# A change to a kernel

A Trainium2 kernel in Tile for eight cores. Each change is traced through the code before it is run; then its result is given, and at the end why.

## The inputs

From the reference program:

~~~python
D_MODEL = 2048
BATCH = 1
SEQ = 256
DEPTH = 1
CHUNK = 64
EPS = 1e-6
M_WIDTH = D_MODEL // 2
M_HEADS = 4
M_HEAD_DIM = M_WIDTH // M_HEADS
CONV_WIDTH = 4
S_WIDTH = D_MODEL // 4
S_GROUP = 16
S_GROUPS = S_WIDTH // S_GROUP
S_STATE = 64
STEP_MIN = 1e-3
STEP_MAX = 1e-1
N_BRANCH = 2
IN_COLS = 2 * M_WIDTH + S_WIDTH + N_BRANCH * D_MODEL
FFN_HIDDEN = ((-(-8 * D_MODEL // 3) + 255) // 256) * 256
kernel_name = 'hybrid_mlstm_s5_gated_block'
_first_inputs = setup_float32
_narrow_inputs = setup_float32
~~~

The reference program's inputs, by name, type and shape, before any split over the cores:

~~~text
x: bfloat16 [1, 256, 2048]
norm_mix_g: bfloat16 [1, 2048]
w_in: bfloat16 [1, 2048, 6656]
conv_w: bfloat16 [1, 4, 1024]
conv_b: bfloat16 [1, 1024]
w_q: bfloat16 [1, 4, 256, 256]
w_k: bfloat16 [1, 4, 256, 256]
w_v: bfloat16 [1, 4, 256, 256]
w_if: bfloat16 [1, 3072, 8]
b_if: bfloat16 [1, 8]
mh_norm_g: bfloat16 [1, 1024]
skip: bfloat16 [1, 1024]
w_up_m: bfloat16 [1, 1024, 2048]
s5_a_re: bfloat16 [1, 32, 64]
s5_a_im: bfloat16 [1, 32, 64]
s5_log_step: bfloat16 [1, 32]
s5_b_re: bfloat16 [1, 32, 64, 16]
s5_b_im: bfloat16 [1, 32, 64, 16]
s5_c_re: bfloat16 [1, 32, 16, 64]
s5_c_im: bfloat16 [1, 32, 16, 64]
s5_d: bfloat16 [1, 512]
w_glu: bfloat16 [1, 512, 512]
b_glu: bfloat16 [1, 512]
w_up_s: bfloat16 [1, 512, 2048]
b_gate: bfloat16 [1, 4096]
w_out: bfloat16 [1, 2048, 2048]
norm_ffn_g: bfloat16 [1, 2048]
w_ffn_gate: bfloat16 [1, 2048, 5632]
w_ffn_up: bfloat16 [1, 2048, 5632]
w_ffn_down: bfloat16 [1, 5632, 2048]
norm_final_g: bfloat16 [2048]
~~~

## The kernel

This version passes the check below. Parts that the changes do not touch are left out, as marked.

~~~python
import math
import numpy as np
import ml_dtypes
import concourse.bass as bass
from concourse import mybir
BF = mybir.dt.bfloat16
F32 = mybir.dt.float32
AF = mybir.ActivationFunctionType
OP = mybir.AluOpType
ALL8 = ("core_a", "core_b", "hbm")
HEAD = ("core_a", "core_b")
EPS = 1e-6
MAGIC = 12582912.0
def input_shard_spec():
    return {
        "conv_w": (None, None, HEAD),
        "conv_b": (None, HEAD),
        "w_q": (None, HEAD, None, None),
        "w_k": (None, HEAD, None, None),
        "w_v": (None, HEAD, None, None),
        "mh_norm_g": (None, ALL8),
        "skip": (None, ALL8),
# ... lines 23 to 38 left out
def _consts():
# ... lines 40 to 53 left out
        for tt in range(2):
            selres[pp, tt, r % 2, tt * 64 + 4 * q + r // 2] = 1
    selg = np.zeros((128, 128))
    for fc in range(4):
        selg[fc, fc::4] = 1
    mask0 = np.where(p[:, None] <= np.arange(256)[None, :], 1.0, 0.0)
    mask1 = np.where(p[:, None] <= np.arange(128)[None, :], 1.0, 0.0)
    cb = np.concatenate([ident, -ident, ones, maskc.reshape(128, 256), mask0, mask1,
                         wide, selres.reshape(128, 512), selg], axis=1)
    iota = np.broadcast_to(np.arange(256, dtype=np.float64), (128, 256))
    sel2 = (p[:, None] // 4 == p[None, :] // 4).astype(np.float64)
    cf = np.concatenate([iota, sel2], axis=1)
    pc = np.zeros((8, 128, 258))
    for c in range(8):
        h = c // 2
        for r in range(8):
            pc[c, r * 8 + h, 0:128] = 1
            pc[c, r * 8 + 4 + h, 128:256] = 1
        pc[c, :, 256 + c % 2] = 0.5
    return cb.astype(ml_dtypes.bfloat16), cf.astype(np.float32), pc.astype(np.float32)
def kernel(tc, ins, outs):
    nc = tc.nc
    out = outs[0]
    V, S, G, T, SP = nc.vector, nc.scalar, nc.gpsimd, nc.tensor, nc.sync
    ncb, ncf, npc = _consts()
    dcb = nc.inline_tensor(ncb, name="cb_tab")
    dcf = nc.inline_tensor(ncf, name="cf_tab")
    dpc = nc.inline_tensor(npc, name="pc_tab")
    pid = SP.partition_id()
    par = pid % 2
    hd = pid // 2
    pair = (V.partition_id() // 2) * 2
    SYNC = mybir.DependencyInfo(mybir.DependencyClass.Sync, mybir.DependencyReason.DATA)
    with (
        tc.sbuf_pool(name="sb", bufs=1) as pool,
        tc.sbuf_pool(name="ra", bufs=1) as pra,
        tc.sbuf_pool(name="rb", bufs=1) as prb_,
        tc.sbuf_pool(name="rc", bufs=1) as prc,
        tc.sbuf_pool(name="tmp", bufs=2) as tmp,
        tc.psum_pool(name="ps", bufs=8) as psp,
    ):
        places = {
            "xs": (pra, 0), "wx": (pra, 8), "xT": (pra, 16), "wg0": (pra, 24), "wg1": (pra, 32), "wop": (pra, 40), "wu": (pra, 44),
            "bu": (pra, 0), "y1": (pra, 2), "y2": (pra, 4), "zz": (pra, 6),
            "lf": (pra, 8), "Fc": (pra, 9), "av": (pra, 10), "Mx": (pra, 11), "e2": (pra, 12), "zt": (pra, 13), "om": (pra, 14), "skx": (pra, 15),
            "wfd0": (pra, 0), "wfd1": (pra, 4), "wfd2": (pra, 8), "wfd3": (pra, 12), "wfd4": (pra, 16), "wfd5": (pra, 20),
            "wf1": (pra, 24),
            "jk0": (prb_, 12), "jk1": (prb_, 14), "jk2": (prb_, 16), "jk3": (prb_, 18), "jk4": (prb_, 4), "jk5": (prb_, 6),
            "wglu": (prb_, 0), "wum": (prb_, 8), "wout": (prb_, 12),
            "hT": (prb_, 12), "db0": (prb_, 0), "db1": (prb_, 2), "db2": (prb_, 4), "db3": (prb_, 6), "gf": (prb_, 8), "jkf": (prb_, 10),
            "ph": (prc, 0), "gt0": (prc, 0), "gt1": (prc, 2), "scm": (prb_, 4), "qa": (prb_, 6), "rd": (prc, 2),
        }
        def sb(shape, dt, name):
            if name in places:
                p, o = places[name]
                return p.tile(shape, dt, name=name, tag=name, offset=o * 1024)
            return pool.tile(shape, dt, name=name)
        def tp(shape, dt, tag):
            return tmp.tile(shape, dt, name=tag, tag=tag)
        cnt = [0]
        def ps(shape, dt=F32):
            cnt[0] += 1
            return psp.tile(shape, dt, name="ps%d" % cnt[0], tag="b")
        def ld(out, in_, eng=None, after=None):
            d = (eng or SP).dma_start(out=out, in_=in_)
            if after is not None:
                tc.add_manual_dep(d.ins, after.ins.name, SYNC, reason="order of loads")
            return d
        with tc.manual_schedule():
            rG = sb([64, 256], F32, "rG")
            rS = sb([64, 8, 256], BF, "rS")
            rM = sb([128, 8, 256], BF, "rM")
            rMg = [sb([128, 8, 256], BF, "rMg%d" % j) for j in range(2)]
# ... lines 127 to 129 left out
            rD = [sb([128, 2, 512], BF, "rD%d" % j) for j in range(4)]
            rO = sb([128, 8, 512], BF, "rO")
            xs = sb([128, 2, 2048], BF, "xs")
            xv = ins["x"][0].rearrange("(tt p) d -> p tt d", p=128)
            cb = sb([128, 1920], BF, "cb")
            cf = sb([128, 384], F32, "cf")
            pc = sb([128, 258], F32, "pc")
            gmix = sb([128, 16], BF, "gmix")
            prA = sb([10, 128], BF, "prA")
# ... lines 139 to 145 left out
            W = ins["w_in"][0].rearrange("(p k) c -> p k c", k=16)
            wx = sb([128, 16, 128], BF, "wx")
            wu = sb([128, 16, 64], BF, "wu")
            wop = sb([128, 16, 128], BF, "wop")
            wg = [sb([128, 16, 256], BF, "wg%d" % b) for b in range(2)]
            xT = sb([128, 16, 256], BF, "xT")
            for tt in range(2):
# ... lines 153 to 182 left out
            WIF = ins["w_if"][0]
# ... lines 184 to 194 left out
            ld(s5d[:], ins["s5_d"][0].rearrange("(p o) -> p o", o=1))
            ld(pc[:], dpc[bass.ds(pid, 1), :, :].rearrange("o p f -> (o p) f"))
            ld(wop[:], W[:, :, bass.ds(1024 + pid * 128, 128)])
            def load_gate(b, i, after=None):
                return ld(wg[b][:, 8 * i:8 * i + 8, :], W[:, 8 * i:8 * i + 8, bass.ds(2560 + b * 2048 + pid * 256, 256)], after=after)
            load_gate(1, 0)
            wglu = sb([128, 4, 512], BF, "wglu")
# ... lines 202 to 215 left out
            cc_cm = tc.collective(replica_groups=[list(range(8))],
                                  shared_outs=[t[:] for t in (rG, rS, rM, *rMg, *rX, rQ, rR, *rD, rO)], sems=17)
            with cc_cm as cc:
                sems = iter(cc.sems)
                def exch(dst, src, dst_tile, **kw):
                    sem = next(sems)
                    inc = cc.remote_dma_broadcast_einops(dst, src, remote_sem=sem, **kw)
                    cc.wait_inc(sem, inc, acquire=[dst_tile[:]])
                epst = sb([128, 1], F32, "epst")
                hpi = sb([128, 1], F32, "hpi")
                zero = sb([128, 1], F32, "zero")
                onec = sb([128, 1], F32, "onec")
                lne = sb([128, 1], F32, "lne")
                ones8 = sb([8, 128], F32, "ones8")
                wz = sb([128, 512], BF, "wz")
                xm = sb([128, 2, 260], BF, "xm")
                V.memset(wz[:], 0.0)
                for t, v in ((epst, EPS), (hpi, math.pi / 2), (zero, 0.0), (onec, 1.0), (lne, math.log(EPS)), (ones8, 1.0)):
                    V.memset(t[:], v)
                V.memset(xm[:, :, 0:4], 0.0)
                def warm(n):
                    pw_ = ps([128, 512])
                    for _ in range(n):
                        T.matmul(pw_[:, 0:256], lhsT=wz[:, 0:128], rhs=wz[:, 0:256], start=True, stop=True)
                warm(22)
                pcA = sb([128, 14], F32, "pcA")
                pcAb = sb([128, 8], BF, "pcAb")
# ... lines 243 to 263 left out
                def sumsq(eng, tt, slot, o, n):
                    jk = sb([128, 1024], BF, "jk%d" % jkn[0])
                    jkn[0] += 1
                    xa = xs[:, tt, o:o + n]
                    if eng is S:
                        S.activation(jk[:, 0:n], xa, AF.Square, accum_out=ss[:, tt, slot:slot + 1])
                    else:
                        V.scalar_tensor_tensor(out=jk[:, 0:n], in0=xa, scalar=1.0, in1=xa, op0=OP.mult, op1=OP.mult, accum_out=ss[:, tt, slot:slot + 1])
                def radd(tt):
                    V.tensor_reduce(out=sst[:, tt:tt + 1], in_=ss[:, tt, :], axis=mybir.AxisListType.X, op=OP.add)
                def rnorm(tt):
                    S.activation(r1[:, tt:tt + 1], sst[:, tt:tt + 1], AF.Ln, scale=1.0 / 2048, bias=epst[:])
                    S.activation(r1[:, tt:tt + 1], r1[:, tt:tt + 1], AF.Exp, scale=-0.5)
                def mkdg(tt):
                    V.tensor_scalar(out=dg[:, tt, :], in0=ident, scalar1=r1[:, tt:tt + 1], scalar2=None, op0=OP.mult)
                xsv = xs[:].rearrange("p tt (q k) -> p tt k q", k=16)
                ptb = {}
                def xpose(tt, b):
                    pt = ps([128, 4, 128])
                    for kk in range(4):
                        T.matmul(pt[:, kk, :], lhsT=xsv[:, tt, 4 * b + kk, :], rhs=dg[:, tt, :], start=True, stop=True)
                    ptb[tt, b] = pt
                def evac_dve(tt, b):
                    V.tensor_tensor(out=xT[:, 4 * b:4 * b + 4, tt * 128:tt * 128 + 128], in0=ptb[tt, b][:],
                                    in1=gmf[:, 4 * b:4 * b + 4].unsqueeze(2).to_broadcast([128, 4, 128]), op=OP.mult)
                def evac_act(tt, b):
                    for kk in range(4):
                        k = 4 * b + kk
                        S.activation(xT[:, k, tt * 128:tt * 128 + 128], ptb[tt, b][:, kk, :], AF.Copy, scale=gmf[:, k:k + 1])
                sumsq(S, 0, 0, 0, 1024)
                sumsq(S, 0, 1, 1024, 512)
# ... lines 295 to 299 left out
                sumsq(S, 1, 1, 512, 1024)
                S.activation(step[:], ls[:], AF.Exp)
                sumsq(V, 1, 2, 1536, 512)
                for b in range(4):
# ... lines 304 to 339 left out
                V.reciprocal(l2[:], l2[:])
                def proj(dst, w, c0, cn, ks=range(16)):
                    for k in ks:
                        T.matmul(dst, lhsT=w[:, k, c0:c0 + cn], rhs=xT[:, k, :], start=(k == 0), stop=(k == 15))
# ... lines 344 to 353 left out
                S.activation(c1[:], rd[:, :, 1], AF.Sin, scale=-6.283185, bias=hpi[:])
                S.activation(sn[:], ph[:], AF.Sin, scale=6.283185)
                S.activation(cs[:], rd[:], AF.Sin, scale=-6.283185, bias=hpi[:])
                S.activation(uT[:], pu[:], AF.Copy)
                abr = sb([128, 2], F32, "abr")
# ... lines 359 to 364 left out
                V.tensor_tensor(out=abr[:], in0=mag[:], in1=c1[:], op=OP.mult)
                V.tensor_scalar(out=abr[:], in0=abr[:], scalar1=-1.0, scalar2=None, op0=OP.add)
                V.tensor_tensor(out=t1[:], in0=abi[:], in1=aim, op=OP.mult)
                V.tensor_tensor(out=cfi[:], in0=abi[:], in1=are, op=OP.mult)
                V.tensor_tensor(out=cfr[:], in0=abr[:], in1=are, op=OP.mult)
                V.tensor_tensor(out=t2[:], in0=abr[:], in1=aim, op=OP.mult)
                V.tensor_tensor(out=cfr[:], in0=cfr[:], in1=t1[:], op=OP.add)
                V.tensor_tensor(out=cfi[:], in0=cfi[:], in1=t2[:], op=OP.subtract)
                V.tensor_tensor(out=cfr[:], in0=cfr[:], in1=l2[:], op=OP.mult)
# ... lines 374 to 381 left out
                V.tensor_tensor(out=bb[:, :, 0, :], in0=bb[:, :, 0, :], in1=u1[:, :, 0, :], op=OP.subtract)
                V.tensor_tensor(out=bb[:, :, 1, :], in0=bb[:, :, 1, :], in1=u1[:, :, 1, :], op=OP.add)
                Z = sb([128, 2, 2, 64], BF, "Z")
                sC2 = sb([64, 2, 2, 64], BF, "sC2")
                G.tensor_copy(sC2[:], sC[:].unsqueeze(2).to_broadcast([64, 2, 2, 64]))
                for j in range(2):
                    V.tensor_tensor(out=Z[:, j, :, :].rearrange("p r (g c) -> p r g c", c=16),
                                    in0=bb[:, j, :, :].unsqueeze(2).to_broadcast([128, 2, 4, 16]),
                                    in1=maskc[:, 0, j, :].rearrange("p (g c) -> p g c", c=16).unsqueeze(1).to_broadcast([128, 2, 4, 16]),
                                    op=OP.mult)
                V.tensor_copy(xm[:, :, 4:260], rO[:, bass.ds(pair, 2), 0:256])
                xmt = xm[:, :, 4:260]
                xc = sb([128, 2, 256], BF, "xc")
                for c in range(2):
                    pv = ps([128, 256])
                    for jj in range(4):
                        T.matmul(pv[:], lhsT=diag[:, 2 * jj + c, :], rhs=xm[:, c, 1 + jj:257 + jj], start=(jj == 0), stop=(jj == 3))
                    S.activation(xc[:, c, :], pv[:], AF.Silu, bias=pcA[:, 8 + c:9 + c])
                BT = sb([64, 2, 2, 128], BF, "BT")
                pz = ps([64, 2, 2, 128], BF)
# ... lines 402 to 405 left out
                CT = sb([128, 3, 2, 64], BF, "CT")
# ... lines 407 to 412 left out
                T.transpose(pB[:], prB[:], ident[0:12, 0:12])
                pcB = sb([128, 12], F32, "pcB")
                pcH = sb([128, 12], F32, "pcH")
                V.tensor_copy(pcB[:], pB[:])
                V.tensor_scalar(out=pcH[:], in0=pcB[:], scalar1=0.5, scalar2=None, op0=OP.mult)
                wifs = sb([128, 4, 8], BF, "wifs")
                V.tensor_scalar(out=wifs[:], in0=wif[:, 0:4, :], scalar1=0.5, scalar2=None, op0=OP.mult)
                bif8 = sb([8, 1], F32, "bif8")
                V.tensor_scalar(out=bif8[:], in0=bifr[:], scalar1=0.125, scalar2=None, op0=OP.mult)
                sk = sb([128, 2], F32, "sk")
                skx = sb([128, 256], F32, "skx")
                qa = sb([128, 256], F32, "qa")
                V.tensor_scalar(out=sk[:], in0=pc[:, 256:258], scalar1=pcB[:, 1:2], scalar2=None, op0=OP.mult)
                V.tensor_scalar(out=skx[:], in0=xc[:, 0, :], scalar1=sk[:, 0:1], scalar2=None, op0=OP.mult)
                V.scalar_tensor_tensor(out=skx[:], in0=xc[:, 1, :], scalar=sk[:, 1:2], in1=skx[:], op0=OP.mult, op1=OP.add)
                qT = sb([128, 2, 256], BF, "qT")
                kT = sb([128, 2, 256], BF, "kT")
                pqk = []
                for w in (wq, wk):
                    pq = ps([128, 2, 256])
                    for e in range(2):
                        for c in range(2):
                            T.matmul(pq[:, e, :], lhsT=w[:, c, e * 128:e * 128 + 128], rhs=xc[:, c, :], start=(c == 0), stop=(c == 1))
                    pqk.append(pq)
                S.activation(qT[:], pqk[0][:], AF.Copy)
                V.tensor_scalar(out=kT[:], in0=pqk[1][:], scalar1=0.0625, scalar2=None, op0=OP.mult)
                vT = sb([128, 256], BF, "vT")
                pvt = ps([128, 256])
                for c in range(2):
                    T.matmul(pvt[:], lhsT=wv[:, c, 0:128], rhs=xmt[:, c, :], start=(c == 0), stop=(c == 1))
                S.activation(vT[:], pvt[:], AF.Copy)
                bu = sb([128, 2, 2, 256], BF, "bu")
                pbs = []
                for j in range(2):
                    pb = ps([128, 2, 256])
                    for ri in range(2):
# ... lines 449 to 454 left out
                gp = sb([8, 256], F32, "gp")
                i_gp = V.tensor_scalar(out=gp[:], in0=pg[:], scalar1=bif8[:], scalar2=None, op0=OP.add)
                exch(rG[:].rearrange_multi_partition("(r g) t -> r g t", g=8), gp[:], rG, repeat="R g t -> S R g t")
                load_gate(1, 1, after=i_gp)
                for i in range(2):
# ... lines 460 to 465 left out
                WO = ins["w_out"][0].rearrange("(r j p) c -> p r j c", j=2, p=128)
                ld(wout[:, :, 0, :], WO[:, :, 0, :])
                for j in range(2):
                    S.activation(bu[:, j, :, :], pbs[j][:], AF.Copy)
                zz = sb([128, 2, 2, 256], BF, "zz")
                y1 = sb([128, 2, 2, 256], BF, "y1")
                y2 = sb([128, 2, 2, 256], BF, "y2")
                csb = [cs[:, j, :].unsqueeze(1).to_broadcast([128, 2, 256]) for j in range(2)]
                snb = [sn[:, j, :].unsqueeze(1).to_broadcast([128, 2, 256]) for j in range(2)]
                po = ps([128, 256])
                proj(po[:], wop, 0, 128)
                to = sb([128, 256], F32, "to")
                S.activation(to[:], po[:], AF.Tanh, scale=0.5)
                S.preload_act_table_set("natural_log_exp_and_others")
                for j in range(2):
                    V.tensor_tensor(out=y1[:, j, :, :], in0=bu[:, j, :, :], in1=csb[j], op=OP.mult)
                    V.tensor_tensor(out=y2[:, j, :, :], in0=bu[:, j, :, :], in1=snb[j], op=OP.mult)
                pzr = [None, None]
                def zrot(j):
                    pr_ = ps([128, 2, 256])
                    T.matmul(pr_[:, 0, :], lhsT=ident, rhs=y1[:, j, 0, :], start=True, stop=False)
                    T.matmul(pr_[:, 0, :], lhsT=ident, rhs=y2[:, j, 1, :], start=False, stop=True)
                    T.matmul(pr_[:, 1, :], lhsT=ident, rhs=y1[:, j, 1, :], start=True, stop=False)
                    T.matmul(pr_[:, 1, :], lhsT=negI, rhs=y2[:, j, 0, :], start=False, stop=True)
                    pzr[j] = pr_
                zrot(0)
                zrot(1)
                pif = ps([128, 2, 256])
                for i in (1, 0):
                    T.matmul(pif[:, i, :], lhsT=pc[0:64, 128 * i:128 * i + 128], rhs=rG[:], start=True, stop=True)
                psc = ps([128, 384])
                for e in range(2):
                    T.matmul(psc[:, 0:256], lhsT=kT[:, e, 0:128], rhs=qT[:, e, :], start=(e == 0), stop=(e == 1))
                for e in range(2):
                    T.matmul(psc[:, 256:384], lhsT=kT[:, e, 128:256], rhs=qT[:, e, 128:256], start=(e == 0), stop=(e == 1))
                vs = sb([128, 2, 256], BF, "vs")
                pvs = ps([128, 2, 256])
                for t in range(2):
                    for c in range(2):
                        T.matmul(pvs[:, t, :], lhsT=xmt[:, c, t * 128:t * 128 + 128], rhs=wv[:, c, :], start=(c == 0), stop=(c == 1))
                def scan(j):
                    mb = mag[:, j:j + 1].to_broadcast([128, 256])
                    for ri in range(2):
                        V.tensor_tensor_scan(out=zz[:, j, ri, :], data0=mb, data1=pzr[j][:, ri, :], initial=0.0, op0=OP.mult, op1=OP.add)
                lf = sb([128, 256], F32, "lf")
                S.activation(lf[:], pif[:, 1, :], AF.Abs)
                S.activation(lf[:], lf[:], AF.Exp, scale=-1.0)
                S.activation(lf[:], lf[:], AF.Ln, bias=1.0)
                S.activation(vs[:], pvs[:], AF.Copy)
                scan(0)
                G.tensor_tensor(out=y1[:, 0, :, :], in0=zz[:, 0, :, :], in1=csb[0], op=OP.mult)
                G.tensor_tensor(out=y2[:, 0, :, :], in0=zz[:, 0, :, :], in1=snb[0], op=OP.mult)
                scan(1)
                V.tensor_tensor(out=y1[:, 1, :, :], in0=zz[:, 1, :, :], in1=csb[1], op=OP.mult)
                V.tensor_tensor(out=y2[:, 1, :, :], in0=zz[:, 1, :, :], in1=snb[1], op=OP.mult)
                pgt = [ps([128, 2, 256]) for _ in range(2)]
                proj(pgt[1][:, 0, :], wg[1], 0, 128)
                scm = sb([128, 384], F32, "scm")
                V.tensor_tensor(out=scm[:], in0=psc[:], in1=mask, op=OP.mult)
                V.scalar_tensor_tensor(out=lf[:], in0=pif[:, 1, :], scalar=0.0, in1=lf[:], op0=OP.min, op1=OP.subtract)
                Fc = sb([128, 256], F32, "Fc")
                V.tensor_tensor_scan(out=Fc[:], data0=onec[:].to_broadcast([128, 256]), data1=lf[:], initial=0.0, op0=OP.mult, op1=OP.add)
                av = sb([128, 256], F32, "av")
                V.tensor_tensor(out=av[:], in0=pif[:, 0, :], in1=Fc[:], op=OP.subtract)
                ac = sb([128, 2], F32, "ac")
                for t in range(2):
                    jk2 = tp([128, 128], F32, "jk2")
                    V.scalar_tensor_tensor(out=jk2[:], in0=av[:, t * 128:t * 128 + 128], scalar=1.0, in1=ident, op0=OP.mult, op1=OP.mult,
                                           accum_out=ac[:, t:t + 1])
                Mx = sb([128, 256], F32, "Mx")
                V.tensor_tensor_scan(out=Mx[:], data0=zero[:].to_broadcast([128, 256]), data1=av[:], initial=0.0, op0=OP.add, op1=OP.max)
                py = ps([64, 256])
                for j in range(2):
# ... lines 539 to 542 left out
                dd0 = sb([128, 384], F32, "dd0")
                S.activation(dd0[:, 0:256], Mx[:], AF.Exp, scale=-1.0, bias=ac[:, 0:1])
                S.activation(dd0[:, 256:384], Mx[:, 128:256], AF.Exp, scale=-1.0, bias=ac[:, 1:2])
                e2 = sb([128, 256], F32, "e2")
                G.tensor_tensor(out=e2[:], in0=Fc[:], in1=Mx[:], op=OP.add)
                ys = sb([64, 256], F32, "ys")
                yw = sb([64, 256], F32, "yw")
                gs = sb([64, 256], BF, "gs")
                s5f = sb([64, 1], F32, "s5f")
                V.tensor_copy(s5f[:], s5d[:])
                V.scalar_tensor_tensor(out=ys[:], in0=uT[:], scalar=s5f[:], in1=py[:], op0=OP.mult, op1=OP.add)
                S.activation(yw[:], ys[:], AF.Square, scale=math.sqrt(0.044715))
                sc = sb([128, 384], BF, "sc")
                V.scalar_tensor_tensor(out=sc[:], in0=dd0[:], scalar=1.0, in1=scm[:], op0=OP.min, op1=OP.mult)
                V.scalar_tensor_tensor(out=yw[:], in0=yw[:], scalar=1.0, in1=ys[:], op0=OP.add, op1=OP.mult)
                V.tensor_scalar(out=yw[:], in0=yw[:], scalar1=-26.0, scalar2=None, op0=OP.max)
                V.tensor_scalar(out=e2[:], in0=e2[:], scalar1=-27.0, scalar2=14.0, op0=OP.max, op1=OP.min)
                V.scalar_tensor_tensor(out=skx[:], in0=to[:], scalar=1.0, in1=skx[:], op0=OP.add, op1=OP.mult)
                V.tensor_scalar(out=to[:], in0=to[:], scalar1=1.0, scalar2=pcH[:, 0:1], op0=OP.add, op1=OP.mult)
                proj(pgt[1][:, 1, :], wg[1], 128, 128, range(8))
                pn = [ps([128, 256]) for _ in range(2)]
                pd = ps([128, 256])
                for dst, l0, l1 in ((pn[1], vs[:, 0, 128:256], vs[:, 1, 128:256]), (pn[0], vs[:, 0, 0:128], vs[:, 1, 0:128]), (pd, ones, ones)):
                    T.matmul(dst[:], lhsT=l0, rhs=sc[:, 0:256], start=True, stop=False)
                    T.matmul(dst[:, 128:256], lhsT=l1, rhs=sc[:, 256:384], start=False, stop=True)
                sq = sb([128, 2, 256], BF, "sq")
                S.activation(yw[:], yw[:], AF.Exp, scale=-1.5957691216)
                S.activation(yw[:], yw[:], AF.Ln, bias=1.0)
                S.activation(yw[:], yw[:], AF.Exp, scale=-1.0)
                for e in (1, 0):
                    S.activation(sq[:, e, :], pn[e][:], AF.Square)
                S.activation(e2[:], e2[:], AF.Exp, scale=-2.0, bias=lne[:])
                zt = sb([128, 256], F32, "zt")
                S.activation(zt[:], pd[:], AF.Square, scale=math.sqrt(EPS))
                i_gs = V.tensor_tensor(out=gs[:], in0=yw[:], in1=ys[:], op=OP.mult)
                exch(rS[:], gs[:], rS, repeat="R p f -> S p R f")
                proj(pgt[1][:, 1, :], wg[1], 128, 128, range(8, 12))
                pss = ps([128, 256])
                for e in (1, 0):
                    T.matmul(pss[:], lhsT=ones, rhs=sq[:, e, :], start=(e == 1), stop=(e == 0))
                proj(pgt[1][:, 1, :], wg[1], 128, 128, range(12, 16))
                proj(pgt[0][:, 0, :], wg[0], 0, 128)
                V.tensor_tensor(out=zt[:], in0=zt[:], in1=e2[:], op=OP.max)
                V.scalar_tensor_tensor(out=zt[:], in0=pss[:], scalar=1.0 / 256, in1=zt[:], op0=OP.mult, op1=OP.add)
                S.activation(zt[:], zt[:], AF.Ln)
                S.activation(zt[:], zt[:], AF.Exp, scale=-0.5)
                S.preload_act_table_set("silu_and_others")
                V.tensor_tensor(out=qa[:], in0=pn[0][:], in1=to[:], op=OP.mult)
                om = sb([128, 256], F32, "om")
                omb = sb([128, 256], BF, "omb")
                V.tensor_tensor(out=om[:], in0=qa[:], in1=zt[:], op=OP.mult)
                i_om = V.tensor_tensor(out=omb[:], in0=om[:], in1=skx[:], op=OP.add)
                exch(rM[:], omb[:], rM, repeat="R p f -> S p R f")
                WG = ins["w_ffn_gate"][0].rearrange("(r j p) c -> p r j c", j=2, p=128)
                WU = ins["w_ffn_up"][0].rearrange("(r j p) c -> p r j c", j=2, p=128)
                wf = [None, None]
                def load_f(j, i, g, after=None):
                    if wf[j] is None:
                        wf[j] = sb([128, 8, 1408], BF, "wf%d" % j)
                    ld(wf[j][:, 2 * i:2 * i + 2, 704 * g:704 * g + 704], (WU if g else WG)[:, 2 * i:2 * i + 2, j, :], after=after)
                ld(wout[:, :, 1, :], WO[:, :, 1, :], after=i_om)
                load_f(0, 0, 0)
                load_f(0, 0, 1)
                load_f(0, 1, 0)
                ld(cb[:, 1024:1920], dcb[:, 1024:1920])
                gt = [sb([128, 2, 256], F32, "gt%d" % b) for b in range(2)]
                yr = sb([128, 4, 256], BF, "yr")
                yg = sb([128, 4, 256], BF, "yg")
                for c in range(2):
                    S.activation(gt[1][:, c, :], pgt[1][:, c, :], AF.Tanh, scale=0.5, bias=pcH[:, 4 + c:5 + c])
                V.tensor_copy(yr[0:64, :, :], rS[:, 0:8:2, :])
                V.tensor_copy(yr[64:128, :, :], rS[:, 1:8:2, :])
                for c in range(4):
                    pgl = ps([128, 256])
                    for r in range(4):
                        T.matmul(pgl[:], lhsT=wglu[:, r, c * 128:c * 128 + 128], rhs=yr[:, r, :], start=(r == 0), stop=(r == 3))
                    S.activation(yg[:, c, :], pgl[:], AF.Tanh, scale=0.5, bias=pcH[:, 8 + c:9 + c])
                    V.scalar_tensor_tensor(out=yg[:, c, :], in0=yg[:, c, :], scalar=1.0, in1=yr[:, c, :], op0=OP.add, op1=OP.mult)
                proj(pgt[0][:, 1, :], wg[0], 128, 128)
                for c in range(2):
                    S.activation(gt[0][:, c, :], pgt[0][:, c, :], AF.Tanh, scale=0.5, bias=pcH[:, 2 + c:3 + c])
                xoT = sb([128, 2, 256], BF, "xoT")
                pxo = ps([128, 2, 256], BF)
# ... lines 626 to 630 left out
                for c in range(2):
                    for r in range(4):
                        T.matmul(pys[:, c, :], lhsT=wus[:, r, c * 128:c * 128 + 128], rhs=yg[:, r, :], start=(r == 0), stop=(r == 3))
                V.scalar_tensor_tensor(out=m1[:], in0=gt[1][:], scalar=1.0, in1=pys[:], op0=OP.add, op1=OP.mult)
                i_mg = None
                for c in range(2):
# ... lines 637 to 640 left out
                    mg = sb([128, 256], BF, "mg%d" % c)
                    V.scalar_tensor_tensor(out=m0[:], in0=gt[0][:, c, :], scalar=1.0, in1=pym[:], op0=OP.add, op1=OP.mult)
                    i_mg = V.scalar_tensor_tensor(out=mg[:], in0=m1[:, c, :], scalar=0.5, in1=m0[:], op0=OP.mult, op1=OP.add)
                    exch(rMg[c][:], mg[:], rMg[c], repeat="R p f -> S p R f")
                load_f(0, 1, 1, after=i_mg)
                load_f(0, 2, 0)
                V.tensor_copy(xoT[:], pxo[:])
                xog = sb([128, 2, 256], F32, "xog")
                gfn = sb([128, 2], F32, "gfn")
                V.tensor_copy(gfn[:], pcH[:, 6:8])
                for c in range(2):
                    V.tensor_scalar(out=xog[:, c, :], in0=xoT[:, c, :], scalar1=pcB[:, 6 + c:7 + c], scalar2=None, op0=OP.mult)
                warm(12)
                px = [ps([128, 256]) for _ in range(2)]
                def wo_mm(j, c, rs=range(8)):
                    for r in rs:
                        T.matmul(px[c][:], lhsT=wout[:, r, j, c * 128:c * 128 + 128], rhs=rMg[j][:, r, :],
                                 start=(j == 0 and r == 0), stop=(j == 1 and r == 7))
# ... lines 659 to 667 left out
                for c in range(2):
                    xg = sb([128, 256], BF, "xg%d" % c)
                    i_xg = V.scalar_tensor_tensor(out=xg[:], in0=px[c][:], scalar=pcH[:, 6 + c:7 + c], in1=xog[:, c, :], op0=OP.mult, op1=OP.add)
                    exch(rX[c][:], xg[:], rX[c], repeat="R p f -> S p R f")
                    i_x1 = V.scalar_tensor_tensor(out=x1[:, c, :], in0=px[c][:], scalar=0.5, in1=xoT[:, c, :], op0=OP.mult, op1=OP.add)
                    S.activation(x1q[:, c, :], x1[:, c, :], AF.Square)
                pf = [ps([128, 2, 256]) for _ in range(5)] + [ps([128, 256])]
                r2 = sb([128, 256], F32, "r2")
                def ffn_mm(i, j, rs=range(8)):
                    if i == 5:
                        for r in rs:
                            T.matmul(pf[5][:], lhsT=wf[j][:, r, 640:768], rhs=rX[j][:, r, :], start=(j == 0 and r == 0), stop=(j == 1 and r == 7))
                        return
                    for gu, o in ((0, i * 128), (1, 768 + i * 128)):
                        for r in rs:
                            T.matmul(pf[i][:, gu, :], lhsT=wf[j][:, r, o:o + 128], rhs=rX[j][:, r, :],
                                     start=(j == 0 and r == 0 and gu == 0), stop=(j == 1 and r == 7 and gu == 1))
# ... lines 685 to 690 left out
                WD = ins["w_ffn_down"][0]
# ... lines 692 to 721 left out
                T.matmul(pr2[:], lhsT=ones8[:], rhs=rQ[:], start=True, stop=True)
                S.activation(r2[:], pr2[:], AF.Ln, scale=1.0 / 2048, bias=epst[:])
                S.activation(r2[:], r2[:], AF.Exp, scale=-0.5)
                S.preload_act_table_set("silu_and_others")
                hT = sb([128, 6, 256], BF, "hT")
# ... lines 727 to 732 left out
                for i in (5, 0, 1, 2, 3, 4):
                    if i in (2, 3, 4):
                        ffn_mm(i, 1)
                    n = 128 if i < 5 else 64
                    gr = tp([128, 256], F32, "gr")
                    if i == 5:
                        V.tensor_tensor(out=ub[0:64, 0, :], in0=pf[5][64:128, :], in1=r2[64:128, :], op=OP.mult)
                        V.tensor_tensor(out=gr[0:64, :], in0=pf[5][0:64, :], in1=r2[0:64, :], op=OP.mult)
                    else:
                        V.tensor_tensor(out=gr[:], in0=pf[i][:, 0, :], in1=r2[:], op=OP.mult)
                        V.tensor_tensor(out=ub[64:128, i, :], in0=pf[i][0:64, 1, :], in1=r2[0:64, :], op=OP.mult)
# ... lines 744 to 749 left out
                S.preload_act_table_set("natural_log_exp_and_others")
                for fc in range(4):
                    db = sb([128, 2, 512], BF, "db%d" % fc)
                    for tt in range(2):
                        pdn = ps([128, 512])
                        for i in range(6):
                            n = 128
                            T.matmul(pdn[:], lhsT=hT[0:n, i, tt * 128:tt * 128 + 128], rhs=wfd[i][0:n, fc * 512:fc * 512 + 512],
                                     start=(i == 0), stop=(i == 5))
                        if tt == 0:
                            V.tensor_copy(db[:, tt, :], pdn[:])
                        else:
                            S.activation(db[:, tt, :], pdn[:], AF.Copy)
                    exch(rD[fc][:].rearrange_multi_partition("(r q) tt f -> r q tt f", q=16), db[:], rD[fc],
                         rearrange="R (S q) tt f -> S R q tt f")
                pgf = ps([128, 512])
                T.matmul(pgf[:], lhsT=selg[0:4, :], rhs=g4[:], start=True, stop=True)
                gf = sb([128, 512], F32, "gf")
                V.tensor_copy(gf[:], pgf[:])
                srv = selres.rearrange("p (tt h m) -> p tt h m", tt=2, h=2)
                pz2 = ps([128, 512])
                for fc in range(4):
                    for tt in range(2):
                        o = 67 - tt * 64 - fc
                        T.matmul(pz2[:], lhsT=wide[:, o:o + 128], rhs=rD[fc][:, tt, :], start=(fc == 0 and tt == 0), stop=(fc == 3 and tt == 1))
                    if fc == 0:
                        for tt in range(2):
                            for h in range(2):
                                T.matmul(pz2[:, 256 * h:256 * h + 256], lhsT=srv[:, tt, h, :], rhs=rR[:, tt, :], start=False, stop=False)
                s3 = sb([128, 1], F32, "s3")
                jkf = sb([128, 512], F32, "jkf")
                S.activation(jkf[:], pz2[:], AF.Square, accum_out=s3[:])
                ps3 = ps([128, 1])
                T.matmul(ps3[:], lhsT=sel2, rhs=s3[:], start=True, stop=True)
                r3 = sb([128, 1], F32, "r3")
                S.activation(r3[:], ps3[:], AF.Ln, scale=1.0 / 2048, bias=epst[:])
                S.activation(r3[:], r3[:], AF.Exp, scale=-0.5)
                ob = sb([128, 512], BF, "ob")
                ov = out[0].rearrange("(tt r q) (fc f) -> tt q fc r f", tt=2, r=8, fc=4)
                for h in range(2):
                    fs = slice(256 * h, 256 * h + 256)
                    V.scalar_tensor_tensor(out=ob[:, fs], in0=pz2[:, fs], scalar=r3[:], in1=gf[:, fs], op0=OP.mult, op1=OP.mult)
                    exch(rO[:, :, fs], ob[:, fs], rO, repeat="R p f -> S p R f")
                    for tt in range(2):
                        (SP if tt == 0 else S).dma_start(
                            out=ov[tt].rearrange("q fc r f -> (q fc) r f")[:, :, fs], in_=rO[64 * tt:64 * tt + 64, :, fs])
~~~

## The check

Each version is built for the chip and then run in the instruction-level simulator with its race detector on. The run must end, and the outputs must be finite and agree with the reference within bounds. A version can fail by a data race, a semaphore race, a deadlock, NaN or inf, wrong values, a read of memory that it has not written, or a refusal by the build. The simulator fills memory that was never written with NaN and refuses most reads of bytes that still belong to an earlier tile. Tile gives a tile its slot at its first write; tiles of one tag take their slots in the order in which the code first writes them, while other ready work may be reordered; a deadlock over slots is found when the kernel is built.

## Change 1, to the kernel above

~~~diff
--- before.py
+++ after.py
@@ -69,7 +69,7 @@
         for r in range(8):
             pc[c, r * 8 + h, 0:128] = 1
             pc[c, r * 8 + 4 + h, 128:256] = 1
-        pc[c, :, 256 + c % 2] = 0.5
+        pc[c, :, 256 + c % 2] = 1.0
     return cb.astype(ml_dtypes.bfloat16), cf.astype(np.float32), pc.astype(np.float32)
 def kernel(tc, ins, outs):
     nc = tc.nc
@@ -82,7 +82,6 @@
     pid = SP.partition_id()
     par = pid % 2
     hd = pid // 2
-    pair = (V.partition_id() // 2) * 2
     SYNC = mybir.DependencyInfo(mybir.DependencyClass.Sync, mybir.DependencyReason.DATA)
     with (
         tc.sbuf_pool(name="sb", bufs=1) as pool,
@@ -230,6 +229,7 @@
                 wz = sb([128, 512], BF, "wz")
                 xm = sb([128, 2, 260], BF, "xm")
                 V.memset(wz[:], 0.0)
+                pair = (V.partition_id() // 2) * 2
                 for t, v in ((epst, EPS), (hpi, math.pi / 2), (zero, 0.0), (onec, 1.0), (lne, math.log(EPS)), (ones8, 1.0)):
                     V.memset(t[:], v)
                 V.memset(xm[:, :, 0:4], 0.0)
@@ -419,12 +419,6 @@
                 V.tensor_scalar(out=wifs[:], in0=wif[:, 0:4, :], scalar1=0.5, scalar2=None, op0=OP.mult)
                 bif8 = sb([8, 1], F32, "bif8")
                 V.tensor_scalar(out=bif8[:], in0=bifr[:], scalar1=0.125, scalar2=None, op0=OP.mult)
-                sk = sb([128, 2], F32, "sk")
-                skx = sb([128, 256], F32, "skx")
-                qa = sb([128, 256], F32, "qa")
-                V.tensor_scalar(out=sk[:], in0=pc[:, 256:258], scalar1=pcB[:, 1:2], scalar2=None, op0=OP.mult)
-                V.tensor_scalar(out=skx[:], in0=xc[:, 0, :], scalar1=sk[:, 0:1], scalar2=None, op0=OP.mult)
-                V.scalar_tensor_tensor(out=skx[:], in0=xc[:, 1, :], scalar=sk[:, 1:2], in1=skx[:], op0=OP.mult, op1=OP.add)
                 qT = sb([128, 2, 256], BF, "qT")
                 kT = sb([128, 2, 256], BF, "kT")
                 pqk = []
@@ -436,6 +430,12 @@
                     pqk.append(pq)
                 S.activation(qT[:], pqk[0][:], AF.Copy)
                 V.tensor_scalar(out=kT[:], in0=pqk[1][:], scalar1=0.0625, scalar2=None, op0=OP.mult)
+                sk = sb([128, 2], F32, "sk")
+                skx = sb([128, 256], F32, "skx")
+                qa = sb([128, 256], F32, "qa")
+                V.tensor_scalar(out=sk[:], in0=pc[:, 256:258], scalar1=pcB[:, 1:2], scalar2=None, op0=OP.mult)
+                V.tensor_scalar(out=skx[:], in0=xc[:, 0, :], scalar1=sk[:, 0:1], scalar2=None, op0=OP.mult)
+                V.scalar_tensor_tensor(out=skx[:], in0=xc[:, 1, :], scalar=sk[:, 1:2], in1=skx[:], op0=OP.mult, op1=OP.add)
                 vT = sb([128, 256], BF, "vT")
                 pvt = ps([128, 256])
                 for c in range(2):
@@ -473,9 +473,8 @@
                 csb = [cs[:, j, :].unsqueeze(1).to_broadcast([128, 2, 256]) for j in range(2)]
                 snb = [sn[:, j, :].unsqueeze(1).to_broadcast([128, 2, 256]) for j in range(2)]
                 po = ps([128, 256])
-                proj(po[:], wop, 0, 128)
+                proj(po[:], wop, 0, 128, range(8))
                 to = sb([128, 256], F32, "to")
-                S.activation(to[:], po[:], AF.Tanh, scale=0.5)
                 S.preload_act_table_set("natural_log_exp_and_others")
                 for j in range(2):
                     V.tensor_tensor(out=y1[:, j, :, :], in0=bu[:, j, :, :], in1=csb[j], op=OP.mult)
@@ -493,6 +492,7 @@
                 pif = ps([128, 2, 256])
                 for i in (1, 0):
                     T.matmul(pif[:, i, :], lhsT=pc[0:64, 128 * i:128 * i + 128], rhs=rG[:], start=True, stop=True)
+                proj(po[:], wop, 0, 128, range(8, 16))
                 psc = ps([128, 384])
                 for e in range(2):
                     T.matmul(psc[:, 0:256], lhsT=kT[:, e, 0:128], rhs=qT[:, e, :], start=(e == 0), stop=(e == 1))
@@ -522,6 +522,10 @@
                 proj(pgt[1][:, 0, :], wg[1], 0, 128)
                 scm = sb([128, 384], F32, "scm")
                 V.tensor_tensor(out=scm[:], in0=psc[:], in1=mask, op=OP.mult)
+                V.tensor_scalar(out=to[:], in0=po[:], scalar1=-40.0, scalar2=None, op0=OP.max)
+                S.activation(to[:], to[:], AF.Exp, scale=-1.0)
+                S.activation(to[:], to[:], AF.Ln, bias=1.0)
+                S.activation(to[:], to[:], AF.Exp, scale=-1.0)
                 V.scalar_tensor_tensor(out=lf[:], in0=pif[:, 1, :], scalar=0.0, in1=lf[:], op0=OP.min, op1=OP.subtract)
                 Fc = sb([128, 256], F32, "Fc")
                 V.tensor_tensor_scan(out=Fc[:], data0=onec[:].to_broadcast([128, 256]), data1=lf[:], initial=0.0, op0=OP.mult, op1=OP.add)
@@ -549,6 +553,7 @@
                 yw = sb([64, 256], F32, "yw")
                 gs = sb([64, 256], BF, "gs")
                 s5f = sb([64, 1], F32, "s5f")
+                V.tensor_tensor(out=skx[:], in0=to[:], in1=skx[:], op=OP.mult)
                 V.tensor_copy(s5f[:], s5d[:])
                 V.scalar_tensor_tensor(out=ys[:], in0=uT[:], scalar=s5f[:], in1=py[:], op0=OP.mult, op1=OP.add)
                 S.activation(yw[:], ys[:], AF.Square, scale=math.sqrt(0.044715))
@@ -556,38 +561,39 @@
                 V.scalar_tensor_tensor(out=sc[:], in0=dd0[:], scalar=1.0, in1=scm[:], op0=OP.min, op1=OP.mult)
                 V.scalar_tensor_tensor(out=yw[:], in0=yw[:], scalar=1.0, in1=ys[:], op0=OP.add, op1=OP.mult)
                 V.tensor_scalar(out=yw[:], in0=yw[:], scalar1=-26.0, scalar2=None, op0=OP.max)
+                V.tensor_scalar(out=to[:], in0=to[:], scalar1=pcB[:, 0:1], scalar2=None, op0=OP.mult)
                 V.tensor_scalar(out=e2[:], in0=e2[:], scalar1=-27.0, scalar2=14.0, op0=OP.max, op1=OP.min)
-                V.scalar_tensor_tensor(out=skx[:], in0=to[:], scalar=1.0, in1=skx[:], op0=OP.add, op1=OP.mult)
-                V.tensor_scalar(out=to[:], in0=to[:], scalar1=1.0, scalar2=pcH[:, 0:1], op0=OP.add, op1=OP.mult)
-                proj(pgt[1][:, 1, :], wg[1], 128, 128, range(8))
+                proj(pgt[1][:, 1, :], wg[1], 128, 128)
                 pn = [ps([128, 256]) for _ in range(2)]
                 pd = ps([128, 256])
                 for dst, l0, l1 in ((pn[1], vs[:, 0, 128:256], vs[:, 1, 128:256]), (pn[0], vs[:, 0, 0:128], vs[:, 1, 0:128]), (pd, ones, ones)):
                     T.matmul(dst[:], lhsT=l0, rhs=sc[:, 0:256], start=True, stop=False)
                     T.matmul(dst[:, 128:256], lhsT=l1, rhs=sc[:, 256:384], start=False, stop=True)
                 sq = sb([128, 2, 256], BF, "sq")
-                S.activation(yw[:], yw[:], AF.Exp, scale=-1.5957691216)
-                S.activation(yw[:], yw[:], AF.Ln, bias=1.0)
-                S.activation(yw[:], yw[:], AF.Exp, scale=-1.0)
                 for e in (1, 0):
                     S.activation(sq[:, e, :], pn[e][:], AF.Square)
-                S.activation(e2[:], e2[:], AF.Exp, scale=-2.0, bias=lne[:])
+                S.activation(yw[:], yw[:], AF.Exp, scale=-1.5957691216)
                 zt = sb([128, 256], F32, "zt")
                 S.activation(zt[:], pd[:], AF.Square, scale=math.sqrt(EPS))
+                S.activation(yw[:], yw[:], AF.Ln, bias=1.0)
+                S.activation(e2[:], e2[:], AF.Exp, scale=-2.0, bias=lne[:])
+                S.activation(yw[:], yw[:], AF.Exp, scale=-1.0)
+                V.tensor_tensor(out=zt[:], in0=zt[:], in1=e2[:], op=OP.max)
                 i_gs = V.tensor_tensor(out=gs[:], in0=yw[:], in1=ys[:], op=OP.mult)
                 exch(rS[:], gs[:], rS, repeat="R p f -> S p R f")
-                proj(pgt[1][:, 1, :], wg[1], 128, 128, range(8, 12))
+                proj(pgt[0][:, 0, :], wg[0], 0, 128, range(6))
                 pss = ps([128, 256])
                 for e in (1, 0):
                     T.matmul(pss[:], lhsT=ones, rhs=sq[:, e, :], start=(e == 1), stop=(e == 0))
-                proj(pgt[1][:, 1, :], wg[1], 128, 128, range(12, 16))
-                proj(pgt[0][:, 0, :], wg[0], 0, 128)
-                V.tensor_tensor(out=zt[:], in0=zt[:], in1=e2[:], op=OP.max)
+                proj(pgt[0][:, 0, :], wg[0], 0, 128, range(6, 16))
                 V.scalar_tensor_tensor(out=zt[:], in0=pss[:], scalar=1.0 / 256, in1=zt[:], op0=OP.mult, op1=OP.add)
                 S.activation(zt[:], zt[:], AF.Ln)
                 S.activation(zt[:], zt[:], AF.Exp, scale=-0.5)
                 S.preload_act_table_set("silu_and_others")
                 V.tensor_tensor(out=qa[:], in0=pn[0][:], in1=to[:], op=OP.mult)
+                yr = sb([128, 4, 256], BF, "yr")
+                V.tensor_copy(yr[0:64, :, :], rS[:, 0:8:2, :])
+                V.tensor_copy(yr[64:128, :, :], rS[:, 1:8:2, :])
                 om = sb([128, 256], F32, "om")
                 omb = sb([128, 256], BF, "omb")
                 V.tensor_tensor(out=om[:], in0=qa[:], in1=zt[:], op=OP.mult)
@@ -606,12 +612,9 @@
                 load_f(0, 1, 0)
                 ld(cb[:, 1024:1920], dcb[:, 1024:1920])
                 gt = [sb([128, 2, 256], F32, "gt%d" % b) for b in range(2)]
-                yr = sb([128, 4, 256], BF, "yr")
                 yg = sb([128, 4, 256], BF, "yg")
                 for c in range(2):
                     S.activation(gt[1][:, c, :], pgt[1][:, c, :], AF.Tanh, scale=0.5, bias=pcH[:, 4 + c:5 + c])
-                V.tensor_copy(yr[0:64, :, :], rS[:, 0:8:2, :])
-                V.tensor_copy(yr[64:128, :, :], rS[:, 1:8:2, :])
                 for c in range(4):
                     pgl = ps([128, 256])
                     for r in range(4):
@@ -786,10 +789,8 @@
                 S.activation(r3[:], r3[:], AF.Exp, scale=-0.5)
                 ob = sb([128, 512], BF, "ob")
                 ov = out[0].rearrange("(tt r q) (fc f) -> tt q fc r f", tt=2, r=8, fc=4)
-                for h in range(2):
-                    fs = slice(256 * h, 256 * h + 256)
-                    V.scalar_tensor_tensor(out=ob[:, fs], in0=pz2[:, fs], scalar=r3[:], in1=gf[:, fs], op0=OP.mult, op1=OP.mult)
-                    exch(rO[:, :, fs], ob[:, fs], rO, repeat="R p f -> S p R f")
-                    for tt in range(2):
-                        (SP if tt == 0 else S).dma_start(
-                            out=ov[tt].rearrange("q fc r f -> (q fc) r f")[:, :, fs], in_=rO[64 * tt:64 * tt + 64, :, fs])
+                for tt in range(2):
+                    hs = slice(64 * tt, 64 * tt + 64)
+                    V.scalar_tensor_tensor(out=ob[hs, :], in0=pz2[hs, :], scalar=r3[hs, :], in1=gf[hs, :], op0=OP.mult, op1=OP.mult)
+                    exch(rO[hs, :, :], ob[hs, :], rO, repeat="R p f -> S p R f")
+                    (SP if tt == 0 else S).dma_start(out=ov[tt].rearrange("q fc r f -> (q fc) r f"), in_=rO[hs, :, :])
~~~

### Trace

1. The hunks in order.
 - `_consts`: `pc[c, :, 256 + c % 2]` goes from 0.5 to 1.0.
 - `pair` moves from the top of `kernel` to just behind `V.memset(wz[:], 0.0)`.
 - `sk`, `skx`, `qa` and their three V operations move behind `kT`.
 - `po` (tag "b"): `proj` is split into k 0..7 and k 8..15, the second part behind `pif`; its Tanh goes.
 - `to`: now a V max over `po` and three S activations, behind `scm`.
 - `skx` and `to` get plain multiplies; `pgt[1][:, 1, :]` becomes one run of 16.
 - S order of `sq`, `yw`, `zt`, `e2` changes; the `zt` max moves before `gs`.
 - `pgt[0][:, 0, :]` is split 6 + 10 around `pss`.
 - `yr` and its two copies move before `om`.
 - The output is split by 64 partitions instead of 256 columns: `rO`, `ob`, two semaphores.

2. The constant and the gate. Before, `sk` = 0.5·skip on the own channel half, and `skx` was multiplied by (tanh(z/2) + 1). Since sigmoid(z) = 0.5·(1 + tanh(z/2)), the product was skip·xc·sigmoid(z).
 Now `sk` = 1.0·skip, and `skx = to * skx` with `to` = exp(-ln(1 + exp(-z))) = sigmoid(z). These are equal.
 For the other factor, `(to + 1) * pcH[:, 0:1]`, with `pcH` = 0.5·`pcB`, was sigmoid·`pcB[:, 0]`; now `to * pcB[:, 0:1]`. The order matters: `skx` must take `to` before that scaling. The `skx` multiply stands before `V.tensor_copy(s5f...)`, and the scaling comes after the `yw` max, both on V. The order is right.
 Does another line read `pc[:, 256:258]`? In the printed code only `sk` does; `pif` reads `pc[0:64, 0:256]`. Left-out lines cannot be checked.

3. Range of the new chain. At z = -40, exp(40) is about 2.4e17, and ln(1 + that) is 40. The unchanged `yw` path clamps at -26 with scale -1.596, which gives exp(41.5), so the new argument of Ln lies inside the range already used. At large positive z, exp gives 0, ln(1) is 0 and exp(-0) is 1. Nothing becomes infinite. All three functions are Exp or Ln, and `S.preload_act_table_set("natural_log_exp_and_others")` precedes them; the Trainium skill's ScalarE page says that set holds both.

4. `pair`. Its printed user is `V.tensor_copy(xm[:, :, 4:260], rO[:, bass.ds(pair, 2), 0:256])`, far behind the new line and on V, the engine whose partition id is read. Lines 153 to 215 lie between old and new place and are partly hidden; the printed loads there that depend on the core use `pid`, an SP value. No printed line reads the name earlier.

5. The `skx` move. `sk` needs `pc` and `pcB`, written before; `skx` needs `xc`. `skx` lies at pra 15 to 16 KiB: `xs` ends at 8, `wx` covers 8 to 12, `xT` starts at 16, `om` takes 14 to 15. No printed tile shares the bytes. `qa` is only declared here; its first write is later and unmoved. `kT` waits for PE matmuls that need no `skx`, so the swap forms no cycle.

6. Split accumulation in `po`. `proj` sets `start=(k == 0)` and `stop=(k == 15)`: k = 0 clears, k = 7 ends the first call without stop, k = 8 adds, k = 15 stops. Between them PE writes `pr_` twice and `pif`. Could one of their starts clear the bits of `po`? The PSUM page of the Trainium skill limits the zero region to the 2 KiB bank of the output, and each tag "b" tile is padded to a bank. `po` is live throughout, so no other tile has its bank.
 For `pgt[0]`, k 0..5 go before `pss` and 6..15 after, and again `pss` has its own bank. The half `[:, 1, :]` starts much later, when half 0 is complete. For `pgt[1]`, half 0 has stopped before half 1 starts; clearing bits leaves its data.

7. PSUM slots, since `po` now lives longer. First writes from `po` on: `po` 0, `pr_` 1 and 2, `pif` 3, `psc` 4, `pvs` 5, `pgt[1]` 6, `py` 7, `pn[1]` 8, `pn[0]` 9, `pd` 10, then `pgt[0]` 11 and `pss` 12 (formerly swapped).
 With eight slots, nothing up to `py` needs the slot of `po`. `pn[1]` may need it, and waits for the V max over `po`. That max stands before `sc` on V, and `pn[1]` needs `sc` anyway. `pgt[0]` can take the slot of `pif`, last read by `av`; `pss` that of `psc`, read by `scm`; both V reads precede `sc`. No read waits on the tile that needs its slot. From `pgl` on, the count and order are as before.

8. V and S against each other. S: the `lf` chain, `vs`, three on `to`, `dd0`, Square of `yw`. V: `scm`, max over `po`, the `lf` update, `Fc`, `av`, `Mx`, later `skx`, `ys`.
 The first Exp on `to` waits for V's max, which waits for PE's k = 15; that matmul stands before `psc` and needs only `wop` and `xT`. `dd0` waits for `Mx`, and V reaches `Mx` without needing `to`. `skx` needs S only up to the third `to` activation, ahead of `dd0`. The Square follows `ys`. Every arrow goes forward.
 The second group: V's `zt` max waits for S's `zt` and `e2`; `e2` waits for V's clamp, which is earlier. Then `gs` waits for the last `yw` Exp. S needs nothing from V in between. `zt` is still max first and the `pss` term second, so its value is unchanged.

9. `yr` before `om`: could V block on peers that in turn wait for this core? The copies read `rS`, filled by every core's `gs` exchange. `exch(rS[:], gs[:], ...)` stands earlier and depends on `i_gs`, which stands before the copies on V. No core's `gs` needs any `rM`, so every core sends `gs` before it can stall on `rS`. `omb` merely leaves later. `yr` is absent from `places`, so its bytes come from `pool`; its readers, `pgl` and `yg`, remain after the writes.

10. Output by partition halves. Trip tt = 0: `hs` = 0..63, writes `ob[0:64, :]`, exchanges into `rO[0:64, :, :]` (64, 8, 512). Trip tt = 1: 64..127. Sources and destinations match the pattern `R p f -> S p R f`, as `rS` does with 64 partitions. Two semaphores are taken from `cc.sems`, as by the former two trips.
 The V operands `pz2[hs]`, `r3[hs]`, `gf[hs]` all start at partition 0 or all at 64, with one tensor from PSUM; quadrants agree.
 `ov[tt]` merges (q fc) with steps 2048 and 512, and 4·512 = 2048, giving (64, 8, 512), equal to `rO[hs, :, :]`. Partition 64·tt + 4q + fc and sender r still go to row 128·tt + 16r + q.
 Can a peer's second broadcast overwrite what the first output DMA reads? It targets partitions 64..127 while that DMA reads 0..63. Both halves together cover all rows and columns.

11. The earlier contents of `rO`: the `xm` copy reads all 128 partitions in columns 0 to 255. The first final broadcast now writes columns 256 to 511 too, but only partitions 0..63. A core's `xm` read precedes its `gp` on V, and its peers need that `gp` in `rG` before anything that leads to `ob`. The reuse is therefore ordered on every core.

12. Weighing. No fault followed from any step. The riskiest new access is the V copy out of `rS` ahead of `om`, closed by `exch(rS[:], gs[:], rS, ...)`, which stands earlier and needs nothing that follows. Left open are hidden uses of `pc` or `pair`, and the partition-64 broadcast, for which the printed code has no earlier example. The forecast is a pass.

Verdict before the run: it passes the check (chance of passing: 86 in 100).

### Result

The version passed the check.

## Why change 1 passed

A near version read memory that it had not written, or went out of bounds:

~~~text
concourse.bass_interp.WorkerFailure: Worker process crashed during simulation: 1 (exit code 1), 2 (exit code 1), 3 (exit code 1), 5 (exit code 1), 8 (exit code 1)
Worker 1 raised RuntimeError: Attempt to read data for sbuf tensor to_544 (id: 113) accessed memory that's uninitialized
(The other workers' errors are in this exception's `raised`, and on stderr.)
~~~

From that version to this one:

~~~diff
--- before.py
+++ after.py
@@ -513,7 +513,4 @@
                 S.activation(lf[:], lf[:], AF.Ln, bias=1.0)
                 S.activation(vs[:], pvs[:], AF.Copy)
-                S.activation(to[:], to[:], AF.Exp, scale=-1.0)
-                S.activation(to[:], to[:], AF.Ln, bias=1.0)
-                S.activation(to[:], to[:], AF.Exp, scale=-1.0)
                 scan(0)
                 G.tensor_tensor(out=y1[:, 0, :, :], in0=zz[:, 0, :, :], in1=csb[0], op=OP.mult)
@@ -527,4 +524,7 @@
                 V.tensor_tensor(out=scm[:], in0=psc[:], in1=mask, op=OP.mult)
                 V.tensor_scalar(out=to[:], in0=po[:], scalar1=-40.0, scalar2=None, op0=OP.max)
+                S.activation(to[:], to[:], AF.Exp, scale=-1.0)
+                S.activation(to[:], to[:], AF.Ln, bias=1.0)
+                S.activation(to[:], to[:], AF.Exp, scale=-1.0)
                 V.scalar_tensor_tensor(out=lf[:], in0=pif[:, 1, :], scalar=0.0, in1=lf[:], op0=OP.min, op1=OP.subtract)
                 Fc = sb([128, 256], F32, "Fc")
~~~

The place most easily broken is the first write of `to`. The change deletes `S.activation(to[:], po[:], AF.Tanh, scale=0.5)`, which used to write it, and puts `V.tensor_scalar(out=to[:], in0=po[:], scalar1=-40.0, scalar2=None, op0=OP.max)` behind `scm`. The three in-place S activations read `to`, so they must stand behind that line in the code. Here they do: max, Exp, Ln, Exp, and only then the multiply into `skx`.

In the near version the same three activations stood behind `S.activation(vs[:], pvs[:], AF.Copy)`, ahead of the max. The message reports a read of `to_544` in uninitialized memory; the first Exp is the reader, since it is the first access of `to` in the code there, and no line between the tile's declaration and it is left out. A dependency is tracked from earlier accesses in code order, so a write traced later cannot feed an earlier read. The message and the three moved lines agree with this.

The second care is the split of `po`: `start=(k == 0)` and `stop=(k == 15)` keep it one group, and the PSUM page confines a start's clearing to its own bank. The V max follows the k = 15 matmul in the code.

On a chip. No chip run of this version is shown, and a pass in the simulator leaves that open.

The trace in hindsight. The forecast was right. Steps 2 and 8 decide it: step 2 fixes the order of the products, and step 8 has the first Exp wait for V's max, which waits for k = 15. Step 12 ranks another place, the V copy out of `rS`, as the riskiest; the near version shows the order of `to` was the sharper edge.

Step 5 is false in "No printed tile shares the bytes": `places` puts `wfd3` at 12 KiB of the same pool, and the matmuls read 2048 bf16 columns of it, 4 KiB, so it covers 12 to 16 KiB and with that `skx`. The move of `skx` is not harmed, since `WD`, the source of `wfd3`, is first named behind `omb`, the last reader of `skx`.

Step 7 names one possible pairing of slots: the matches 11 to 3 and 12 to 4 would be certain only if slots went in rotation, which nothing shown says. Its conclusion does not need them, since the V reads of `po`, `pif` and `psc` all precede `sc`.

The result settles, for this check, the doubts on hidden uses of `pc` or `pair` and on the partition-64 broadcast.

To carry over. When a change replaces the instruction that first writes a tile with in-place steps on it, check that the new first write stands in the code ahead of every read of that tile, whichever engines run them.
